# A change to a kernel

A Trainium2 kernel in raw Bass. Each change is traced through the code before it is run; then its result is given, and at the end why.

## The inputs

From the reference program:

~~~python
D_MODEL = 1024
BATCH = 1
SEQ = 256
DEPTH = 2
HG_HEADS = 4
HG_KDIM = 128
HG_VDIM = 128
HG_CHUNK = 64
ATT_GROUPS = ((128, 1), (512, 4), (2048, 16))
N_GROUPS = 3
ATT_HEADS = 4
ATT_DIM = 128
ROPE_THETA = 500000.0
ROPE_DIM = ATT_DIM // 4
D_FF = 4 * D_MODEL
EPS = 1e-6
HG_QK_W = HG_HEADS * HG_KDIM
HG_V_W = HG_HEADS * HG_VDIM
ATT_W = ATT_HEADS * ATT_DIM
ATT_QKV_W = 3 * N_GROUPS * ATT_W
SPLITS = (HG_QK_W, HG_QK_W, HG_V_W, HG_V_W, ATT_QKV_W, D_MODEL, D_MODEL)
N_IN = HG_QK_W + HG_QK_W + HG_V_W + HG_V_W + ATT_QKV_W + D_MODEL + D_MODEL
PLE_DIM = 256
HEAD_DIM = 64
DIFF_HEADS = 4
DIFF_QK = 2 * HEAD_DIM
DIFF_V = 2 * HEAD_DIM
FOX_HEADS = 4
FOX_DIM = HEAD_DIM
RET_HEADS = 4
RET_DIM = HEAD_DIM
WA = DIFF_HEADS * DIFF_V
WB = FOX_HEADS * FOX_DIM
WC = RET_HEADS * RET_DIM
MIX_WIDTH = WA + WB + WC
IN_SIZES = (DIFF_HEADS * DIFF_QK, DIFF_HEADS * DIFF_QK, WA, WB, WB, WB, FOX_HEADS, WC, WC, WC, WC)
IN_COLS = sum(IN_SIZES)
Q_BLOCK = 128
RET_CHUNK = 128
def setup_inputs(seed=0):
    out = dict(first_inputs(seed))
    for name, value in second_inputs(seed + 1).items():
        if name != "x":
            out[name + "_2"] = value
    return out
def setup_inputs(seed=0):
    import zlib
    import numpy as np
    out = dict(_drawn_inputs(seed))
    spreads = {}
    factors = {'ple_norm_2': 3.126, 'norm1_g': 3.14, 'hg_norm_g': 2.84, 'lambda_q2_2': 4.423}
    for name, (base, spread) in spreads.items():
        noise = np.random.default_rng([zlib.crc32(name.encode()), seed]).standard_normal(out[name].shape)
        drawn = base * np.exp(spread * noise) if base else spread * noise
        out[name] = __import__('jax').numpy.asarray(drawn.astype(out[name].dtype))
    for name, factor in factors.items():
        out[name] = (out[name] * factor).astype(out[name].dtype)
    return out
~~~

## The kernel

This version passes the check below. Parts that the changes do not touch are left out, as marked.

~~~python
import itertools
import numpy as np
import concourse.bass as bass
from concourse import mybir
from contextlib import ExitStack
F32 = mybir.dt.float32
F32R = mybir.dt.float32r
BF16 = mybir.dt.bfloat16
I8 = mybir.dt.int8
U32 = mybir.dt.uint32
ALU = mybir.AluOpType
ACT = mybir.ActivationFunctionType
AX = mybir.AxisListType
P = 128
T = 2
# ... lines 16 to 23 left out
class Sig:
# ... lines 25 to 27 left out
    def at(self, *key):
        return self.sem, self.place[key]
    def inc(self, *key):
        assert self.keys[self.n] == key, (self.sem.name, self.keys[self.n], key)
        self.n += 1
        return self.sem, 1
    def part(self, name):
        return Part(self, name)
# ... lines 36 to 38 left out
    def at(self, *key):
        return self.whole.at(self.name, *key)
    def inc(self, *key):
        return self.whole.inc(self.name, *key)
class Own:
    def __init__(self, sem):
        self.sem, self.n = sem, 0
    def inc(self):
        self.n += 1
        return self.sem, 1
    def now(self):
        return self.sem, self.n
# ... lines 51 to 54 left out
        self.side, self.flags, self.fine, self.second = [], set(), False, None
# ... lines 56 to 189 left out
def program(nc, dr, cf, cb, ci, out):
    ctx = ExitStack()
    with ctx:
# ... lines 193 to 196 left out
        def sig(name, *keys):
            if len(keys) == 1 and isinstance(keys[0], list):
                return Sig(sem("s_" + name), keys[0])
            return Sig(sem("s_" + name), itertools.product(*[range(k) if isinstance(k, int) else k for k in keys]))
# ... lines 201 to 220 left out
        sm = sb("sm", [P, 256])
# ... lines 222 to 225 left out
        BASE = sb("BASE", [P, 8])
# ... lines 227 to 308 left out
        LB, OMB, lt = sm[:, 0:4], sm[:, 4:8], sm[:, 8:32]
        ss, rs, r4 = sm[:, 32:34], sm[:, 34:36], sm[:, 40:44]
        NLAM, lp, LF = sm[:, 80:82], sm[:, 84:88], sm[:, 88:136]
        r8 = sm[:, 200:208].rearrange("p (t h) -> p t h", t=2)
        q2, r2, r1 = sm[:, 208:210], sm[:, 210:212], sm[:, 212:214]
        s4 = sm[:, 216:220].rearrange("p (t n) -> p t n", t=2)
        rows, gains_in = {}, []
        for l in range(2):
            for key, ap, n in ((("n1", l), dr["norm1_g"], 8), (("n2", l), dr["norm2_g"], 8), (("nm", l), dr["norm_mix_2"], 8),
                               (("nf", l), dr["norm_ffn_2"], 8), (("pn", l), dr["ple_norm_2"], 8),
# ... lines 319 to 352 left out
        TURNS += [(k, l) for l in range(2) for k in (("nm", "mx", "pt", "nf", "pn") if l else ("nm", "mx", "nf", "pt", "pn"))]
# ... lines 354 to 356 left out
        NORMS = [("n1", 0), ("n2", 0), ("n1", 1), ("n2", 1), ("nf", 0), ("pn", 0), ("nm", 1), ("nf", 1), ("pn", 1), ("last", 0),
# ... lines 358 to 361 left out
        roots = ([("n1", 0)] + states[0] + [("n2", 0), ("n1", 1)] + states[1] + [("n2", 1), ("two", 0), ("two", 1)] + tails[0]
                 + [("nf", 0), ("pn", 0), ("nm", 1)] + tails[1] + [("nf", 1), ("pn", 1), ("last", 0), ("last", 1)])
        rsd = sig("rsd", roots)
# ... lines 365 to 367 left out
                                                      ("o2", 1), ("pg", 1)) for j in range(2) for t in range(T)])
        gt, gcol, cst = sig("gt", 2), sig("gcol", 2), sig("cst", 1)
        bounds_v = sig("bounds_v", [("lba", 0), ("lbs", 0)])
        lba, lbe, lbs = bounds_v.part("lba"), sig("lbe", 1), bounds_v.part("lbs")
        HEADS = [0, 1, 4, 5, 6, 7, 8, 9]
        ev1 = sig("ev1", 2, 17, 2)
        hx = sig("hx", 2, HEADS, 2)
        rope, qkh, qkv = sig("rope", 2, HEADS[2:]), sig("qkh", 2, HEADS[2:]), sig("qkv", 2, HEADS[2:])
        hsg, hqv, hka, hkv = sig("hsg", 2, 2), sig("hqv", 2, 2), sig("hka", 2, 2), sig("hkv", 2)
        hs = sig("hs", [(l, li, b) for l in range(2) for li in range(9) for b in range(2 if li == 0 else 1)])
        hr, hax, hpv = sig("hr", 2, 8), sig("hax", 2), sig("hpv", 2, 2)
        hq_ = sig("hsq", [(b, l, t) for b in (1, 2) for l in range(2) for t in range(T)])
        hsq, dsq = hq_.part(1), hq_.part(2)
        hgd = sig("hgd", 2, 2)
        tasks = [(1, l, i) for l in range(2) for i in range(8)] + [(2, l, i) for l in range(2) for i in range(12)]
        att = [sig(x, tasks) for x in ("scored", "masked", "maxed", "exped", "turned", "copied", "valued")]
        (sc1, smk1, mx1, ex1, tr1a, pa1, pv1), (sc2, smk2, mx2, ex2, tr2, pa2, pv2) = ([x.part(b) for x in att] for b in (1, 2))
        tr1b, pd1 = (sig(x, [(l, i) for l in range(2) for i in range(4, 8)]) for x in ("tr1b", "pd1"))
        oad = sig("oad", 2, 2)
        zsa, zsb, bra, yy = sig("zsa", 2), sig("zsb", 2), sig("bra", 2, 2, 2), sig("yy", 2, 2, 2)
        MLP = [("m1", 0, n) for n in range(8)] + [("m1", 1, n) for n in range(8)] + [("m2", 0, n) for n in range(6)]
        mr, mu = sig("mr", [k + (t,) for k in MLP for t in range(T)]), sig("mu", [k + (t,) for k in MLP for t in range(T)])
        MLPR = [k + (r,) for k in MLP for r in range(1 if k == ("m2", 0, 5) else 2)]
        mt, mth, mtl = sig("mt", MLPR), sig("mth", MLPR), sig("mtl", MLPR)
        tg, n2q = sig("tg", 2), sig("n2q", 1)
        par_a, par_v = sig("par_a", [("lame", 0), ("rth", 0)]), sig("par_v", [("lama", 0), ("lamd", 0), ("rtl", 0)])
        (lame, rth), (lama, lamd, rtl) = (par_a.part(x) for x in ("lame", "rth")), (par_v.part(x) for x in ("lama", "lamd", "rtl"))
        e2 = sig("e2", 2, ("qkb", "vf", "qa", "ka", "va", "qkc", "vgc"), 2)
        H2X = ("qb", "kb", "qa", "ka", "qkc")
        hx2, q2h, q2v, rot2 = sig("hx2", 2, H2X, 2), sig("q2h", 2, H2X), sig("q2v", 2, H2X[:-1]), sig("rot2", 2, 2)
        rcp2, dp2 = sig("rcp2", 2, 12), sig("dp2", 2, range(4, 12))
        lfe, fz, fe, fl, lf, fxc, cum = sig("lfe", 2, 2), sig("fz", 2), sig("fe", 2), sig("fl", 2), sig("lf", 2), sig("fxc", 2), sig("cum", 2)
        dm, dn = sig("dm", 2, 12), sig("dn", 2, 2)
        rs2, rm2, rp2, rmu, rsq, ret = (sig("rs2", 2, 4), sig("rm2", 2, 4), sig("rp2", 2, 2), sig("rmu", 2), sig("rsq", 2),
                                        sig("ret", 2))
        pgs, pgm, fin = sig("pgs", 2, 2, 2), sig("pgm", 2, 2, 2), sig("fin", 2)
        fin_a, gf = sig("fin_a", 1), sig("gf", T)
# ... lines 405 to 411 stand in the diff
        zeroed, fold = sig("zeroed", 3), sig("fold", 2)
# ... lines 413 to 419 stand in the diff
        ya, yd, scm, sx = sig("ya", NE), sig("yd", NE), sig("scm", (NE - 1,), 2, 2), sig("sx", (NE - 1,), 2, 2)
        left = sig("left", 1)
        FN = FE // 512
        over_v, over_p = [], []
        for e in range(NE):
            over_v += [("sel", e), ("xg", e, 0), ("xg", e, 1), ("ptm", e)]
            over_p += [("gx", e, 0), ("gx", e, 1), ("pt", e)]
            for u in range(e * FN, e * FN + FN):
                over_v += [("h", u), ("hc", u)]
                over_p += [("w", 6 * u + k) for k in range(4)] + [("ht", u), ("w", 6 * u + 4), ("w", 6 * u + 5)]
            over_v += [("y", e)] + [("x", e, t, j) for t in range(T) for j in range(2)]
            over_p += [("sc", e, t, j) for t in range(T) for j in range(2)]
        over_v, over_p, f_sil = sig("over_v", over_v), sig("over_p", over_p), sig("over_a", NG1)
        f_sel, f_xg, f_ptm, f_h, f_hc, f_y, f_x = (over_v.part(x) for x in ("sel", "xg", "ptm", "h", "hc", "y", "x"))
        f_gx, f_pt, f_w, f_ht, f_sc = (over_p.part(x) for x in ("gx", "pt", "w", "ht", "sc"))
        def sync():
            sp = nc.sync
            xv = dr["x"][0].rearrange("(t p) d -> p t d", p=P)
            sp.dma_start(CF[:, 0:128], cf[:, 0:128]).then_inc(ld_i, 16)
            sp.dma_start(X[:, :, 0:512], xv[:, :, 0:512]).then_inc(ld_x, 16)
            sp.dma_start(X[:, :, 512:1024], xv[:, :, 512:1024]).then_inc(ld_y, 16)
            loads = iter(range(NP + 1))
            j = next(loads)
            for cut in range(NP + 1):
                if cut == first[("moe", "g", 1, 0)]:
                    sp.wait_ge(*cnt.at(0))
                    yield
                if cut == moe_end + 1:
                    yield
                    i = 0
                    for e in range(NE):
                        for n in range(FE // 512):
                            cs = slice(n * 512, n * 512 + 512)
                            src = [dr[w][0, e, kp * 512:kp * 512 + 512, cs].rearrange("(k p) n -> p k n", p=P)
                                   for w in ("moe_w_gate_2", "moe_w_up_2") for kp in range(2)]
                            src += [dr["moe_w_down_2"][0, e, n * 512 + kp * 256:n * 512 + kp * 256 + 256, :].rearrange(
                                "(k p) n -> p k n", p=P) for kp in range(2)]
# ... lines 457 to 501 left out
        def gpsimd():
            pool = nc.gpsimd
            own = Own(sem("p_step"))
            pool.memset(HALF[:, :], -0.5)
            pool.memset(BASE[:, :], float(np.exp(1.0))).then_inc(*own.inc())
            def half_of(o):
                return HALF[:, 0:8].rearrange("p (t h) -> p t h", t=2) if len(o.shape) == 3 else HALF[:, 0:o.shape[1]]
            def root(o, s, key, ready):
                pool.wait_ge(*ready)
                pool.tensor_scalar(o, s, EPS, None, ALU.add).then_inc(*own.inc())
                pool.wait_ge(*own.now())
                pool.tensor_tensor(o, o, half_of(o), ALU.pow).then_inc(*rsd.inc(*key))
            def state_roots(l):
                for t in range(T):
                    root(r4, r4, ("state", l, t), mean.at("state", l, t))
            root(rs, ss, ("n1", 0), ssq.at("n1", 0))
            state_roots(0)
            root(rs, ss, ("n2", 0), ssq.at("n2", 0))
            pool.wait_ge(*xadd.at("o1", 0, 1, 1))
            pool.memset(ZERO, 0.0).then_inc(*zeroed.inc(0))
            pool.wait_ge(*zeroed.at(0))
            for e in range(NE):
                pool.dma_start(rows_dr[e * P:e * P + P, :], ZERO).then_inc(d_zero, 16)
            root(rs, ss, ("n1", 1), ssq.at("n1", 1))
            state_roots(1)
            root(rs, ss, ("n2", 1), ssq.at("n2", 1))
            root(r1, ss, ("two", 0), n2q.at(0))
            root(r2, q2, ("two", 1), mean.at("two", 1))
            for l in range(2):
                pool.wait_ge(*fz.at(l))
                pool.tensor_tensor(LF[:, 16:24], BASE[:, :], LF[:, 16:24], ALU.pow).then_inc(*fe.inc(l))
                for t in range(T):
                    z4, p1, p2 = (x.rearrange("p (h d) -> p h d", h=8) for x in (ZT2[:, t, :], R1, R2))
                    A = rotA[:, t, :].unsqueeze(1).to_broadcast([P, 8, 64])
                    B = rotB[:, t, :].unsqueeze(1).to_broadcast([P, 8, 64])
                    pool.wait_ge(*e2.at(l, "qkc", t))
                    if t:
                        pool.wait_ge(*rot2.at(l, 0))
                    pool.tensor_tensor(p1, z4, A, ALU.mult)
                    pool.tensor_tensor(p2[:, :, 0:32], z4[:, :, 32:64], B[:, :, 0:32], ALU.mult)
                    pool.tensor_tensor(p2[:, :, 32:64], z4[:, :, 0:32], B[:, :, 32:64], ALU.mult).then_inc(*own.inc())
                    pool.wait_ge(*own.now())
                    pool.tensor_tensor(z4, p1, p2, ALU.add).then_inc(*rot2.inc(l, t))
                for t in range(T):
                    root(r4, r4, ("diff", l, t), mean.at("diff", l, t))
# ... lines 547 to 552 stand in the diff
            for t in range(T):
                for c in range(2):
                    pool.indirect_dma_start(rows_dr, bass.IndirectOffsetOnAxis(ap=IDX[c][:, t:t + 1], axis=0), XN[:, t, :], None,
                                            bounds_check=NE * P - 1, oob_is_err=False).then_inc(d_rows, 16)
            pool.wait_ge(d_rows, 64)
            for e in range(1, NE):
                if e > 1:
                    pool.wait_ge(*ya.at(e - 2))
                    pool.wait_ge(*yd.at(e - 2))
                    pool.dma_start(sums_dr[(e - 2) * P:(e - 1) * P, :], YE).then_inc(d_out, 16)
                    pool.wait_ge(d_out, 16 * (e - 1))
                pool.dma_start(YE, rows_dr[e * P:e * P + P, :]).then_inc(d_in, 16)
                pool.wait_ge(d_in, 16 * e)
            pool.wait_ge(*ya.at(NE - 2))
            pool.wait_ge(*yd.at(NE - 2))
            pool.dma_start(sums_dr[(NE - 2) * P:(NE - 1) * P, :], YE).then_inc(d_out, 16)
            for t in range(T):
                if t:
                    pool.wait_ge(*fold.at(t - 1))
                pool.memset(ar(2560, 2048), 0.0).then_inc(*zeroed.inc(1 + t))
                pool.wait_ge(*zeroed.at(1 + t))
                if t == 0:
                    pool.wait_ge(d_out, 16 * (NE - 1))
                for c in range(2):
                    pool.indirect_dma_start(YB[:, c, :], None, sums_dr, bass.IndirectOffsetOnAxis(ap=IDX[c][:, t:t + 1], axis=0),
                                            bounds_check=(NE - 1) * P - 1, oob_is_err=False).then_inc(d_back[t], 16)
            yield
            yield
            yield
            root(rs, ss, ("pn", 1), ssq.at("pn", 1))
            for t in range(T):
                o = rs[:, t:t + 1]
                pool.wait_ge(*ssq.at("last", t))
                pool.tensor_scalar(o, s4[:, t, 1:2], s4[:, t, 0:1], EPS, ALU.add, ALU.add).then_inc(*own.inc())
                pool.wait_ge(*own.now())
                pool.tensor_tensor(o, o, HALF[:, 0:1], ALU.pow).then_inc(*rsd.inc("last", t))
        def tensor():
# ... lines 590 to 1024 left out
            def experts():
# ... lines 1026 to 1030 left out
                half(("nf", 1), X, 1, (xadd.at("o2", 1, 1, 1), None))
# ... lines 1032 to 1057 left out
                def prep(e):
                    yield
                    for hf, bk in enumerate((7, 3)):
                        if (e, hf) == (0, 0):
                            pe.wait_ge(*gsel.at(e))
                            pe.wait_ge(*xnm.at(0))
# ... lines 1064 to 1251 left out
            for l in range(2):
# ... lines 1253 to 1316 left out
                for n in range(2):
# ... lines 1318 to 1321 left out
                    for t in range(T):
# ... lines 1323 to 1330 left out
                        if (n, t) == (1, 0):
                            half(("nf", l), X, 0, (xadd.at("o2", l, 0, 1), None))
                        free[bk + t] = xadd.at("o2", l, n, t)
                if l == 0:
                    lane.side.append(ple_turn())
                    mlp("m2", 0, FF2, ("nf", 0), None)
                else:
                    yield from experts()
# ... lines 1339 to 1373 left out
        def scalar():
# ... lines 1375 to 1386 left out
            def half(key, h, gains, hi=XTH, nch=4, b0=6):
                for r in range(nch // 2):
# ... lines 1389 to 1392 left out
                    else:
                        act.activation(hi[:, d0, :], pv[:, 0, :], ACT.Copy, scale=gains[2 * r])
                        act.activation(hi[:, d0 + 1, :], pv[:, 1, :], ACT.Copy, scale=gains[2 * r + 1]).then_inc(*xh.inc(*key, h, r))
            def gain4(key, h):
                return [gc(key, 4 * h + c) for c in range(4)]
            def norm(key, x0, x1):
                for t, x in enumerate((x0, x1)):
                    if x is not None:
                        act.wait_ge(*x)
                    m = act.activation(XN[:, t, :], X[:, t, :], ACT.Square, scale=D ** -0.5, accum_out=ss[:, t:t + 1])
                m.then_inc(*ssq.inc(*key))
            def gains():
                yield
                act.wait_ge(*lba.at(0))
                act.activation(lt[:, 12:20], lt[:, 4:12], ACT.Exp).then_inc(*lbe.inc(0))
            def head_task(l, g):
                for t in range(T):
                    act.wait_ge(*acc(("in1", l, g), t))
                    if (g, t) == (0, 0):
                        act.wait_ge(*rsd.at("n1", l))
                    act.mul(ZT[:, t, :], PS[:, 4 + t, :], rs[:, t:t + 1]).then_inc(*ev1.inc(l, g, t))
                yield
                for b in range(2):
# ... lines 1416 to 1419 left out
                    elif g == 1:
                        act.wait_ge(*hx.at(l, g, b))
                        act.activation(TOT[:, sl], PS[:, 6 + b, :], ACT.Sigmoid)
                        act.activation(HK[:, sl], PS[:, 6 + b, :], ACT.Sigmoid, scale=-1.0).then_inc(*hka.inc(l, b))
# ... lines 1424 to 1434 left out
            def hgrn(l):
# ... lines 1436 to 1439 left out
                for t in range(T):
# ... lines 1441 to 1443 left out
                    act.activation(SG[:, 0:512], PS[:, 2 + t, :], ACT.Square, scale=P ** -0.5).then_inc(*hsq.inc(l, t))
                    yield
                lane.flags.add(("hgrn", l))
            def plain(l, g, o, fn):
                for t in range(T):
                    act.wait_ge(*acc(("in1", l, g), t))
                    act.activation(o[t], PS[:, 4 + t, :], fn, scale=rs[:, t:t + 1]).then_inc(*ev1.inc(l, g, t))
            def attend1(l):
                def score(i):
                    b, t, h, nk = i % 2, i // 4, i % 4, 3 * P * (i // 4 + 1)
                    act.wait_ge(*mx1.at(l, i))
                    act.activation(SC[:, b, 0:nk], SC[:, b, 0:nk], ACT.Exp, scale=-1.0, bias=sm[:, 48 + 4 * b:49 + 4 * b],
                                   accum_out=sm[:, 64 + 4 * t + h:65 + 4 * t + h]).then_inc(*ex1.inc(l, i))
# ... lines 1457 to 1465 left out
            def mlp(s, l, F, nkey, start):
                key, ng = (s, l), -(-F // 512)
                for n in range(ng + 1):
                    w = min(512, F - n * 512)
                    if n < ng:
# ... lines 1471 to 1477 left out
                        for t in range(T):
                            act.wait_ge(*acc((key, kind, n), t))
                            if (n, t) == (0, 0):
                                act.wait_ge(*rsd.at(*nkey))
                            act.activation(HM[:, t, 0:w], PS[:, 4 + t, 0:w], fn, scale=rs[:, t:t + 1]).then_inc(*mr.inc(s, l, n, t))
# ... lines 1483 to 1497 left out
            def second_params():
# ... lines 1499 to 1501 left out
                act.activation(lp, lp, ACT.Exp).then_inc(*lame.inc(0))
# ... lines 1503 to 1567 left out
            def two_norms():
                half(("nm", 0), 1, gain4(("nm", 0), 1))
                for t in range(T):
                    act.wait_ge(*xadd.at("m1", 1, 1, 1))
                    act.activation(NJ[2 * t], X[:, t, :], ACT.Square, scale=D ** -0.5, accum_out=ss[:, t:t + 1])
                    m = act.activation(NJ[2 * t + 1], XN[:, t, :], ACT.Square, scale=D ** -0.5, accum_out=q2[:, t:t + 1])
                m.then_inc(*n2q.inc(0))
            def qk_task(l, name, to, rot=False):
                for t in range(T):
                    act.wait_ge(*acc(("in2", l, name), t))
                    act.mul(ZT2[:, t, :], PS[:, (2 if name == "qa" else 4) + t, :], rs[:, t:t + 1]).then_inc(*e2.inc(l, name, t))
# ... lines 1579 to 1589 left out
            def fox_gate(l):
                for t in range(T):
                    act.wait_ge(*acc(("in2", l, "vf"), t))
                    act.mul(VB[:, t, :], PS[:, 4 + t, 0:256], rs[:, t:t + 1]).then_inc(*e2.inc(l, "vf", t))
# ... lines 1594 to 1598 left out
            def qkb_task(l):
                for t in range(T):
                    act.wait_ge(*acc(("in2", l, "qkb"), t))
                    if t == 0:
                        act.wait_ge(*(rsd.at("nm", 1) if l else rs0.at(0)))
                    act.mul(QB[:, t, :, 0:64], PS[:, 2 + t, 0:256].rearrange("p (h d) -> p h d", h=4), rs[:, t:t + 1])
                    act.mul(KB[:, t, :, 0:64], PS[:, 2 + t, 256:512].rearrange("p (h d) -> p h d", h=4),
                            rs[:, t:t + 1]).then_inc(*e2.inc(l, "qkb", t))
# ... lines 1607 to 1614 left out
            def diff_norm(l, t):
# ... lines 1616 to 1618 left out
                act.activation(SQ, MIX[:, t, 0:512], ACT.Square, scale=P ** -0.5).then_inc(*dsq.inc(l, t))
# ... lines 1620 to 1622 left out
            def attend2(l):
                def ready(i):
                    return (("qkb", l) if i < 4 else ("ka", l)) in lane.flags
                def score(i):
                    b, w = i % 4, P * ((i // 2 if i < 4 else i // 4 - 1) + 1)
                    act.wait_ge(*mx2.at(l, i))
                    for j in range(2):
                        m = act.activation(SC3[:, b, j * w:j * w + w], SC3[:, b, j * w:j * w + w], ACT.Exp, scale=-1.0,
                                           bias=sm[:, 48 + 4 * b + j:49 + 4 * b + j], accum_out=sm2[:, 2 * b + j:2 * b + j + 1])
# ... lines 1632 to 1645 left out
                    if i == 7:
                        lane.side.append(diff_norm(l, 0))
                    if i == 11:
                        lane.side.insert(0, begin(diff_norm(l, 1)))
                return lane.soft(12, 2, False, ready, score, turn, value)
            def retention(l):
                for _ in range(3):
                    yield
                q3 = SQ.rearrange("p (t h d) -> p t h d", t=2, h=4)
                act.wait_ge(*rmu.at(l))
                act.activation(q3, MIX[:, :, 768:1024].rearrange("p t (h d) -> p t h d", h=4), ACT.Square,
                               scale=0.125).then_inc(*rsq.inc(l))
                yield
            def ple_turn():
                for _ in range(6):
                    yield
                half(("pt", 0), 0, [None] * 2, PTH, 2)
            def ple_product(j):
                act.wait_ge(*acc(("pp", 1), j))
                for t in range(T):
                    act.copy(PJ[t][j], PS[:, (4, 0)[j] + t, :]).then_inc(*pjd.inc(j, t))
            def begin(task):
                next(task)
                return task
            def put_va(l, t):
                act.wait_ge(*acc(("in2", l, "va"), t))
                act.mul(VA[:, t, :], PS[:, 4 + t, :], rs[:, t:t + 1]).then_inc(*e2.inc(l, "va", t))
            def put_vgc(l, t):
                act.wait_ge(*acc(("in2", l, "vgc"), t))
                act.mul(VC[:, t, :], PS[:, 4 + t, 0:256], rs[:, t:t + 1])
                act.activation(GC[:, t, :], PS[:, 4 + t, 256:512], ACT.Silu, scale=rs[:, t:t + 1]).then_inc(*e2.inc(l, "vgc", t))
            def experts():
                half(("nf", 1), 1, gain4(("nf", 1), 1))
                norm(("nf", 1), xadd.at("o2", 1, 1, 1), None)
                ple_product(0)
                act.wait_ge(*rsd.at("nf", 1))
                for t in range(T):
# ... lines 1683 to 1692 stand in the diff
                    for hf, bk in enumerate((7, 3)):
                        act.wait_ge(*gx.at(e, hf))
                        for c in range(4):
                            m = act.activation(XTH[:, 4 * hf + c, sl], PS[:, bk, c * P:c * P + P], ACT.Copy, scale=gc(("nf", 1), 4 * hf + c))
                        m.then_inc(*xgh.inc(e, hf))
                        if hf == 1:
                            lane.flags.add(("xg", e))
                        yield
                    if e == NE - 1:
                        yield
                def up1(kind, e, n):
                    for kp in range(2):
                        lane.take((("moe", kind, e, n), kp))
                        yield kp
                        lane.tick()
                def turn(i):
                    act.wait_ge(*et.at(i))
                    act.copy(HTH[:, :, 0:P], PS[:, 6, :].rearrange("p (c m) -> p c m", c=4)).then_inc(*eth.inc(i))
                def put_back(e):
                    act.wait_ge(*wdone.at(final[("moe", "d", e, FE // 512 - 1)]))
                    act.copy(YE[:, 0:512], PS[:, 0, :]).then_inc(*ya.inc(e))
                    yield
                    yield
                task = prep(0)
                while ("xg", 0) not in lane.flags:
                    next(task)
                lane.side.append(task)
                ple_product(1)
                act.wait_ge(*cnt.at(0))
                yield
                order = [(e, n) for e in range(NE) for n in range(FE // 512)]
                for i in range(NG1):
                    e, n = order[i]
                    if n == 0 and ("xg", e) not in lane.flags:
                        lane.drain()
                    for kp in up1("g", e, n):
                        if i and kp == 0:
# ... lines 1730 to 1755 left out
            for l in range(2):
# ... lines 1757 to 1807 left out
                for n in range(2):
                    lane.take((("out2", l, n), 1))
                    if n == 1:
                        half(("nf", l), 0, gain4(("nf", l), 0))
                if l == 0:
                    lane.side.append(ple_turn())
                    mlp("m2", 0, FF2, ("nf", 0), None)
                else:
                    yield from experts()
# ... lines 1817 to 1820 left out
                for n in range(2):
# ... lines 1822 to 1827 left out
                    for t in range(T):
                        act.wait_ge(*acc(("pg", 0, n), t))
                        if (n, t) == (0, 0):
                            act.wait_ge(*rsd.at("pn", 0))
                        act.activation(SGT[:, t, n * 512:n * 512 + 512], PS[:, 4 + t, :], ACT.Sigmoid,
                                       scale=rs[:, t:t + 1]).then_inc(*pgs.inc(0, n, t))
            def gate(n, t):
                act.wait_ge(*acc(("pg", 1, n), t))
                if (n, t) == (0, 0):
                    act.wait_ge(*rsd.at("pn", 1))
                act.activation(SGT[:, t, n * 512:n * 512 + 512], PS[:, (6, 0)[n] + t, :], ACT.Sigmoid,
                               scale=rs[:, t:t + 1]).then_inc(*pgs.inc(1, n, t))
            def squares(n, t):
                cs = slice(n * 512, n * 512 + 512)
                act.wait_ge(*xadd.at("pg", 1, n, t))
                m = act.activation(SGT[:, t, cs], X[:, t, cs], ACT.Square, scale=D ** -0.5, accum_out=s4[:, t, n:n + 1])
# ... lines 1844 to 1859 left out
            act.wait_ge(*rsd.at("last", 1))
            act.wait_ge(*gf.at(1))
            act.mul(XN[:, 1, 512:1024], XN[:, 1, 512:1024], rs[:, 1:2]).then_inc(*fin_a.inc(0))
            act.wait_ge(*fin_a.at(0))
            act.dma_start(out[0, P:2 * P, 512:1024], XN[:, 1, 512:1024]).then_inc(s_out, 16)
        def vector():
# ... lines 1866 to 1887 left out
            def gains():
# ... lines 1889 to 1893 left out
                dve.wait_ge(*own.now())
# ... lines 1895 to 1898 left out
                dve.wait_ge(*own.now())
                dve.reciprocal(lt[:, 20:24], lt[:, 20:24]).then_inc(*own.inc())
                dve.wait_ge(*own.now())
                dve.tensor_tensor(LB, lt[:, 16:20], lt[:, 20:24], ALU.mult).then_inc(*own.inc())
                dve.wait_ge(*own.now())
                dve.tensor_scalar(OMB, LB, -1.0, 1.0, ALU.mult, ALU.add).then_inc(*lbs.inc(0))
            def head_task(l, g):
# ... lines 1906 to 1908 left out
                if g >= 4:
# ... lines 1910 to 1917 left out
                    dve.wait_ge(*own.now())
# ... lines 1919 to 1943 left out
            def hgrn(l):
                dve.memset(AR[:, 12288:13312], 0.0).then_inc(*own.inc())
                tot, alt = TOT, TT
                for li, w in enumerate(LEVELS):
                    yield
                    dve.wait_ge(*own.now())
# ... lines 1950 to 1984 left out
                for t in range(T):
# ... lines 1986 to 1988 left out
                    dve.wait_ge(*rsd.at("state", l, t))
                    dve.tensor_tensor(g3, g3, r4.unsqueeze(2).to_broadcast([P, 4, P]), ALU.mult).then_inc(*own.inc())
                    dve.wait_ge(*own.now())
# ... lines 1992 to 1994 left out
            def attend1(l):
                def score(i):
                    t, b = i // 4, i % 2
                    n = 3 * P * (t + 1)
                    s2, mx = SC[:, b, 0:n], sm[:, 48 + 4 * b:49 + 4 * b]
# ... lines 2000 to 2015 left out
                def value(i):
                    t, h = i // 4, i % 4
                    if h == 3:
                        den, rden = sm[:, 64 + 4 * t:68 + 4 * t], sm[:, 72 + 4 * t:76 + 4 * t]
                        dve.wait_ge(*ex1.at(l, i))
                        dve.reciprocal(rden, den).then_inc(*own.inc())
                        dve.wait_ge(*own.now())
# ... lines 2023 to 2038 left out
            def mlp(s, l, F, nkey, start):
                key, ng = (s, l), -(-F // 512)
                for n in range(ng + 1):
                    w = min(512, F - n * 512)
                    if n < ng:
# ... lines 2044 to 2052 left out
                        for t in range(T):
# ... lines 2054 to 2057 left out
                            dve.scalar_tensor_tensor(out=hm_, in0=PS[:, 4 + t, 0:w], scalar=rs[:, t:t + 1], in1=hm_, op0=ALU.mult,
# ... lines 2059 to 2073 left out
            def second_params():
# ... lines 2075 to 2077 left out
                for l in range(2):
                    for j in range(2):
                        dve.tensor_tensor(LQ[:, l, 2 * j, :], LQ[:, l, 2 * j, :], LQ[:, l, 2 * j + 1, :], ALU.mult).then_inc(*own.inc())
                        dve.wait_ge(*own.now())
# ... lines 2082 to 2103 left out
            def two_norms():
# ... lines 2105 to 2107 left out
                dve.wait_ge(*rsd.at("two", 0))
                dve.tensor_tensor(q2, q2, r1, ALU.mult).then_inc(*own.inc())
                dve.wait_ge(*own.now())
                dve.tensor_tensor(q2, q2, r1, ALU.mult).then_inc(*mean.inc("two", 1))
                dve.wait_ge(*rsd.at("two", 1))
                dve.tensor_tensor(rs, r1, r2, ALU.mult).then_inc(*rs0.inc(0))
# ... lines 2114 to 2116 left out
            for l in range(2):
# ... lines 2118 to 2151 left out
                for n in range(2):
                    for _ in lane.up(("brb", l, n), 1):
                        pass
                    for t in range(T):
# ... lines 2156 to 2160 left out
                        dve.wait_ge(*own.now())
# ... lines 2162 to 2189 left out
            def fox_gate(l):
                x, y, z = LF[:, 0:8], LF[:, 8:16], LF[:, 16:24]
                for t in range(T):
# ... lines 2193 to 2195 left out
                    dve.scalar_tensor_tensor(out=LF[:, 4 * t:4 * t + 4], in0=PS[:, 4 + t, 256:260], scalar=rs[:, t:t + 1],
# ... lines 2197 to 2199 left out
                dve.wait_ge(*own.now())
# ... lines 2201 to 2203 left out
                dve.wait_ge(*own.now())
# ... lines 2205 to 2224 left out
            def diff_norm(l, t):
# ... lines 2226 to 2229 left out
                dve.wait_ge(*rsd.at("diff", l, t))
# ... lines 2231 to 2233 left out
            def attend2(l):
# ... lines 2235 to 2238 left out
                def score(i):
# ... lines 2240 to 2242 left out
                    mx = sm[:, 48 + 4 * b:50 + 4 * b]
# ... lines 2244 to 2256 left out
                def turn(i):
# ... lines 2258 to 2261 left out
                    m = dve.reciprocal(rd2, den)
                    if kind == "diff":
                        m.then_inc(*own.inc())
                        dve.wait_ge(*own.now())
# ... lines 2266 to 2287 left out
            def retention(l):
# ... lines 2289 to 2304 left out
                dve.wait_ge(*own.now())
                dve.tensor_scalar(r8, r8, 1.0 / 64, None, ALU.mult).then_inc(*own.inc())
                dve.wait_ge(*own.now())
# ... lines 2308 to 2311 left out
                dve.wait_ge(*rsd.at("ret", l, 0))
                dve.tensor_tensor(m3, m3, rb, ALU.mult).then_inc(*own.inc())
                dve.wait_ge(*own.now())
# ... lines 2315 to 2318 left out
                half(("pt", 0), 0, [None] * 2, PTH, PTL, 2)
            def begin(task):
                next(task)
                return task
            nfg = [gc(("nf", 1), c) for c in range(8)]
            def select(e, g, pc, slot, done):
                for t in range(T):
                    k = 8 * t + e
                    if g is not None:
                        m = dve.tensor_scalar(g[:, t, :], count, slot[:, k:k + 1], None, ALU.is_equal)
                    if pc is not None:
                        m = dve.tensor_scalar(pc[:, t, :], count, slot[:, k:k + 1], COMB[:, k:k + 1], ALU.is_equal, ALU.mult)
                m.then_inc(*done)
            def experts():
                half(("nf", 1), 1, gain4(("nf", 1), 1))
                dve.wait_ge(*rt.at(0))
                dve.tensor_copy(LT, PS[0:8, 6, 0:256]).then_inc(*lgt.inc(0))
                def te(ap):
                    return ap.rearrange("p (t e) -> p t e", t=2)
                lg = te(PS[:, 6, 256:272])
                mx, f8, oh, o1 = (te(sm[:, o:o + 16]) for o in (152, 168, 184, 228))
                d1, e1, w1, w2 = (sm[:, o:o + 2] for o in (246, 248, 250, 252))
                shape = [P, 2, 8]
                io = iota8.unsqueeze(1).to_broadcast(shape)
                dve.wait_ge(*rtt.at(0))
                for t in range(T):
                    m = dve.max(mx[:, t, :], lg[:, t, :])
                m.then_inc(*own.inc())
                dve.wait_ge(*own.now())
                for t in range(T):
                    m = dve.max_index(idx[:, t, :], mx[:, t, :], lg[:, t, :])
                m.then_inc(*own.inc())
                dve.wait_ge(*own.now())
                dve.tensor_copy(f8, idx[:, :, :]).then_inc(*own.inc())
                dve.wait_ge(*own.now())
                dve.tensor_tensor(o1, io, f8[:, :, 0:1].to_broadcast(shape), ALU.is_equal)
                dve.tensor_tensor(oh, io, f8[:, :, 1:2].to_broadcast(shape), ALU.is_equal).then_inc(*own.inc())
# ... lines 2356 to 2366 stand in the diff
                select(0, GPM, None, SLOT, gsel.inc(0))
                dve.tensor_scalar(SLOT2, SLOT, -128.0, None, ALU.add)
                dve.tensor_reduce(sm[:, 244:245], PS[:, 6, 16:24], AX.X, ALU.max).then_inc(*own.inc())
                dve.wait_ge(*own.now())
                dve.tensor_copy(CNT[:, :], sm[:, 244:245]).then_inc(*cnt.inc(0))
# ... lines 2372 to 2378 stand in the diff
                    dve.tensor_tensor(o2, oh, w2.unsqueeze(2).to_broadcast(shape), ALU.mult).then_inc(*own.inc())
                    dve.wait_ge(*own.now())
                    dve.tensor_tensor(te(COMB), te(COMB), o2, ALU.add).then_inc(*own.inc())
                    dve.wait_ge(*own.now())
                def places():
                    for c, one in enumerate((o1, oh)):
                        at, far, sl = te(sm[:, 136:152]), sm[:, 88 + 4 * c:90 + 4 * c], sm[:, 96 + 4 * c:98 + 4 * c]
                        dve.tensor_tensor(at, one, te(SLOT), ALU.mult).then_inc(*own.inc())
                        dve.wait_ge(*own.now())
                        dve.tensor_reduce(sl, at, AX.X, ALU.add).then_inc(*own.inc())
                        dve.wait_ge(*own.now())
                        dve.tensor_scalar(far, sl, float(P + 1), 4096.0, ALU.is_ge, ALU.mult)
                        dve.scalar_tensor_tensor(out=sl, in0=f8[:, :, c], scalar=float(P), in1=sl, op0=ALU.mult, op1=ALU.add).then_inc(*own.inc())
                        dve.wait_ge(*own.now())
                        dve.scalar_tensor_tensor(out=sl, in0=sl, scalar=-1.0, in1=far, op0=ALU.add, op1=ALU.add).then_inc(*own.inc())
                        dve.wait_ge(*own.now())
                        m = dve.tensor_copy(IDX[c][:, :], sl)
# ... lines 2396 to 2401 stand in the diff
                        m = dve.scalar_tensor_tensor(out=X[:, t, :], in0=YB[:, c, :], scalar=w[:, t:t + 1], in1=X[:, t, :],
                                                     op0=ALU.mult, op1=ALU.add)
                        if c == 0:
                            m.then_inc(*own.inc())
                            dve.wait_ge(*own.now())
                    m.then_inc(*fold.inc(t))
                def prep(e):
                    b = e % 2
                    sl = slice(b * P, b * P + P)
                    if e == NE - 1:
                        select(e, None, PCM, SLOT, gsel.inc(e))
                    yield
                    for hf, bk in enumerate((7, 3)):
                        dve.wait_ge(*xgh.at(e, hf))
                        for c in range(4):
                            cc = 4 * hf + c
                            m = dve.scalar_tensor_tensor(out=XTL[:, cc, sl], in0=PS[:, bk, c * P:c * P + P], scalar=nfg[cc],
                                                         in1=XTH[:, cc, sl].bitcast(F32), op0=ALU.mult, op1=ALU.subtract)
                        m.then_inc(*xgl.inc(e, hf))
# ... lines 2421 to 2430 stand in the diff
                        yield
                def up1(kind, e, n):
                    for kp in range(2):
                        lane.take((("moe", kind, e, n), kp))
                        yield kp
                        lane.tick()
                def turn(i):
                    dve.wait_ge(*eth.at(i))
                    dve.tensor_tensor(HTL[:, :, 0:P], PS[:, 6, :].rearrange("p (c m) -> p c m", c=4), HTH[:, :, 0:P].bitcast(F32),
                                      ALU.subtract).then_inc(*etl.inc(i))
                def put_back(e):
                    dve.wait_ge(*wdone.at(final[("moe", "d", e, FE // 512 - 1)]))
                    dve.tensor_copy(YE[:, 512:1024], PS[:, 1, :]).then_inc(*yd.inc(e))
                    yield
                    yield
                task = prep(0)
                while ("xg", 0) not in lane.flags:
                    next(task)
                lane.side.append(task)
                dve.wait_ge(*cnt.at(0))
                yield
                order = [(e, n) for e in range(NE) for n in range(FE // 512)]
                for i in range(NG1):
                    e, n = order[i]
                    if n == 0 and ("xg", e) not in lane.flags:
                        lane.drain()
                    for kp in up1("g", e, n):
                        if i and kp == 0:
                            turn(i - 1)
                    for kp in up1("u", e, n):
                        pass
# ... lines 2462 to 2467 stand in the diff
                        unfold(n // 2 - 1)
                    if i:
                        e, n = order[i - 1]
                        for _ in lane.down(("moe", "d", e, n), 2):
                            pass
                        if n == FE // 512 - 1:
                            lane.side.append(put_back(e))
                lane.drain()
                turn(NG1 - 1)
                yield
                fallback()
                yield
                lane.take((("moe", "d", NE - 1, FE // 512 - 1), 0))
                dve.wait_ge(*wdone.at(moe_end - 1))
                dve.tensor_copy(YE[:, 512:1024], PS[:, 1, :]).then_inc(*yd.inc(NE - 1))
                for j in range(2):
                    for t in range(T):
                        xo = X[:, t, j * 512:j * 512 + 512]
                        dve.wait_ge(*scm.at(NE - 1, j, t))
                        dve.tensor_tensor(xo, PS[:, (6, 0)[j] + t, :], xo, ALU.add).then_inc(*sx.inc(NE - 1, j, t))
                half(("pn", 1), 0, gain4(("pn", 1), 0))
                half(("pn", 1), 1, gain4(("pn", 1), 1), b0=0)
                lane.take((("moe", "d", NE - 1, FE // 512 - 1), 1))
            def fallback():
                dve.wait_ge(*wl.at(moe_end - 1, 1))
                for e in range(NE):
                    select(e, G2, PC2, SLOT2, f_sel.inc(e))
                    for hf in range(2):
                        dve.wait_ge(*f_gx.at(e, hf))
                        for c in range(4):
                            m = dve.tensor_scalar(XG2[:, 4 * hf + c, :], PS[:, 6 + hf, c * P:c * P + P], nfg[4 * hf + c], None, ALU.mult)
                        m.then_inc(*f_xg.inc(e, hf))
                    dve.wait_ge(*f_pt.at(e))
                    dve.tensor_copy(PT2, PS[:, 7, 0:256]).then_inc(*f_ptm.inc(e))
                    for n in range(FE // 512):
                        u = e * (FE // 512) + n
# ... lines 2504 to 2516 left out
            for l in range(2):
# ... lines 2518 to 2563 left out
                for n in range(2):
                    lane.take((("out2", l, n), 1))
                    for t in range(T):
                        if (n, t) == (1, 0):
                            half(("nf", l), 0, gain4(("nf", l), 0))
# ... lines 2569 to 2571 left out
                if l == 0:
                    lane.side.append(ple_turn())
                    mlp("m2", 0, FF2, ("nf", 0), None)
                else:
                    yield from experts()
# ... lines 2577 to 2615 left out
            for t in range(T):
# ... lines 2617 to 2619 left out
                dve.wait_ge(*rsd.at("last", t))
                dve.tensor_scalar(XN[:, t, 0:w], XN[:, t, 0:w], rs[:, t:t + 1], None, ALU.mult).then_inc(*fin.inc(t))
# ... lines 2622 to 2680 left out
def kernel(**inputs):
    from concourse import bacc as _bacc
    from concourse.bass_utils import run_bass_kernel_spmd as _run
# ... lines 2684 to 2697 left out
~~~

## The check

Each version is built for the chip and then run in the instruction-level simulator with its race detector on. The run must end, and the outputs must be finite and agree with the reference within bounds. A version can fail by a data race, a semaphore race, a deadlock, NaN or inf, wrong values, a read of memory that it has not written, or a refusal by the build. The simulator fills memory that was never written with NaN and refuses most reads of bytes that still belong to an earlier tile.

## Change 1, to the kernel above

~~~diff
--- before.py
+++ after.py
@@ -405,7 +405,7 @@
         NG1 = NE * (FE // 512)
         route_p = sig("route_p", [("rt", 0), ("rtt", 0), ("cntp", 0)])
         route_v = sig("route_v", [("lgt", 0), ("sel", 0), ("gd", 0), ("cnt", 0)])
-        route_a = sig("route_a", [("xnm", 0), ("ge", 0)])
+        ge = sig("ge", 1)
         rt, rtt, cntp = (route_p.part(x) for x in ("rt", "rtt", "cntp"))
         lgt, sel, gd, cnt = (route_v.part(x) for x in ("lgt", "sel", "gd", "cnt"))
         place = sig("place", 1)
@@ -413,7 +413,7 @@
         d_zero, d_rows, d_in, d_out = (sem(x) for x in ("d_zero", "d_rows", "d_in", "d_out"))
         d_back = [sem(f"d_back{t}") for t in range(T)]
         pjd = sig("pjd", 2, T)
-        xnm, ge = route_a.part("xnm"), route_a.part("ge")
+        xnm = sig("xnm", 1)
         gsel, gx, xgh, xgl, ptt, ptm = (sig("gsel", (0, NE - 1)), sig("gx", NE, 2), sig("xgh", NE, 2), sig("xgl", NE, 2),
                                         sig("ptt", (NE - 1,)), sig("ptm", (NE - 1,)))
         es, hm, et, eth, etl = (sig(x, NG1) for x in ("es", "hm", "et", "eth", "etl"))
@@ -547,6 +547,12 @@
                 root(r8, r8, ("ret", l, 0), mean.at("ret", l, 0))
                 for key in (("nf", 0), ("pn", 0), ("nm", 1)) if l == 0 else (("nf", 1),):
                     root(rs, ss, key, ssq.at(*key))
+            d1, e1 = sm[:, 246:248], sm[:, 248:250]
+            pool.wait_ge(*rsd.at("nf", 1))
+            pool.wait_ge(*gd.at(0))
+            pool.tensor_tensor(d1, d1, rs, ALU.mult).then_inc(*own.inc())
+            pool.wait_ge(*own.now())
+            pool.tensor_tensor(e1, BASE[:, 0:2], d1, ALU.pow).then_inc(*ge.inc(0))
             pool.wait_ge(d_zero, 16 * NE)
             pool.wait_ge(*xnm.at(0))
             pool.wait_ge(*place.at(0))
@@ -1683,10 +1689,6 @@
                     m = act.mul(XN[:, t, :], X[:, t, :], rs[:, t:t + 1])
                 m.then_inc(*xnm.inc(0))
                 lane.take((("pp", 1), 0))
-                act.wait_ge(*gd.at(0))
-                for t in range(T):
-                    m = act.activation(sm[:, 248 + t:249 + t], sm[:, 246 + t:247 + t], ACT.Exp, scale=rs[:, t:t + 1])
-                m.then_inc(*ge.inc(0))
                 def prep(e):
                     sl = slice((e % 2) * P, (e % 2) * P + P)
                     yield
@@ -2356,11 +2358,6 @@
                 dve.wait_ge(*own.now())
                 dve.tensor_tensor(te(SEL), o1, oh, ALU.add).then_inc(*sel.inc(0))
                 dve.tensor_tensor(d1, mx[:, :, 1], mx[:, :, 0], ALU.subtract).then_inc(*gd.inc(0))
-                dve.wait_ge(*ge.at(0))
-                dve.tensor_scalar(w1, e1, 1.0, None, ALU.add).then_inc(*own.inc())
-                dve.wait_ge(*own.now())
-                dve.reciprocal(w1, w1).then_inc(*own.inc())
-                own_w1 = own.now()
                 dve.wait_ge(*cntp.at(0))
                 dve.tensor_tensor(SLOT, PS[:, 6, 0:16], SEL, ALU.mult).then_inc(*own.inc())
                 dve.wait_ge(*own.now())
@@ -2372,7 +2369,11 @@
                 lane.take((("pp", 1), 0))
                 def shares():
                     o2 = te(sm[:, 136:152])
-                    dve.wait_ge(*own_w1)
+                    dve.wait_ge(*ge.at(0))
+                    dve.tensor_scalar(w1, e1, 1.0, None, ALU.add).then_inc(*own.inc())
+                    dve.wait_ge(*own.now())
+                    dve.reciprocal(w1, w1).then_inc(*own.inc())
+                    dve.wait_ge(*own.now())
                     dve.tensor_tensor(w2, e1, w1, ALU.mult)
                     dve.tensor_tensor(te(COMB), o1, w1.unsqueeze(2).to_broadcast(shape), ALU.mult).then_inc(*own.inc())
                     dve.wait_ge(*own.now())
@@ -2396,6 +2397,8 @@
                         if c == 0:
                             yield
                     m.then_inc(*place.inc(0))
+                    yield
+                    shares()
                 def unfold(t):
                     dve.wait_ge(d_back[t], 32)
                     for c, w in enumerate((w1, w2)):
@@ -2421,10 +2424,6 @@
                         if hf == 1:
                             lane.flags.add(("xg", e))
                         yield
-                    if e == 0:
-                        shares()
-                        yield
-                        yield from places()
                     if e == NE - 1:
                         dve.wait_ge(*ptt.at(e))
                         dve.tensor_copy(PTM, PS[:, 7, 0:256]).then_inc(*ptm.inc(e))
@@ -2462,6 +2461,8 @@
                     dve.wait_ge(*es.at(i))
                     dve.wait_ge(*wdone.at(final[("moe", "u", e, n)]))
                     dve.tensor_tensor(HX[:, i % 2, :], PS[:, 5, :], HX[:, i % 2, :], ALU.mult).then_inc(*hm.inc(i))
+                    if i == 0:
+                        lane.side.append(places())
                     if n == 2 and e + 1 < NE:
                         lane.side.append(prep(e + 1))
                     if e == NE - 1 and n in (3, 5):
~~~

### Trace

1. Hunks in order.
   - `route_a` goes. `ge = sig("ge", 1)` and `xnm = sig("xnm", 1)` get a semaphore each, one more in total.
   - Pool gains a multiply into `d1` (`sm[:, 246:248]`) and a pow into `e1` (`sm[:, 248:250]`), after waits on `rsd` and `gd`.
   - ScalarE loses the `gd` wait and two Exp activations.
   - VectorE's header loses the `ge` wait, the `w1` add and reciprocal, the `own` wait between them and `own_w1`.
   - `shares()` now starts with the `ge` wait and builds `w1`.
   - `places()` gains a yield and a call to `shares()`.
   - `prep(0)` loses both calls. `places()` is queued on `lane.side` at `i == 0`.

2. Signals. With one integer key, `sig` builds `itertools.product(range(1))`, so the only key is `(0,)`. `ge.inc(0)`, `ge.at(0)`, `xnm.inc(0)` and `xnm.at(0)` all use it with value 1. Pool alone raises `ge` and ScalarE alone raises `xnm`, so the split keeps two engines off one counter. `gd` stays in `route_v` as lgt 1, sel 2, gd 3, cnt 4, all from VectorE, and Pool's wait is for 3. The Trainium skill's overview gives 256 semaphores per core. The printed part cannot yield the total, so that stays unseen.

3. Pool operands. `d1` is [P,2], `rs` is `sm[:, 34:36]` [P,2] and `BASE[:, 0:2]` is [P,2]. All are SBUF, which GpSimd can reach. `BASE` is filled with e by Pool's memset. That memset carries `own` increment 1, and the first `root` waits on a later `own.now()`, so it has completed. `tensor_tensor` with `ALU.pow` on `BASE` already occurs in the fox gate.

4. Does Pool read a finished `rs`? The last root of the loop is `("nf", 1)`, and `pool.wait_ge(*rsd.at("nf", 1))` stands before the multiply. The next writer of `rs` is Pool's `("pn", 1)` root, much later on the same engine. `d1` comes from VectorE's subtract carrying `gd.inc(0)`, which Pool waits on. The pow reads `d1` after `pool.wait_ge(*own.now())`. VectorE does not read `d1` again, so the in-place write loses nothing.

5. Values. Before: exp(`rs[t]` * `d1[t]`) per column t. After: e ** (`d1[t]` * `rs[t]`). `d1` is second maximum minus first, so at most 0 and the power is at most 1. Rounding e to fp32 costs a relative error near 1e-7 times the exponent. The shares stay w1 = 1/(1+e1) and w2 = e1*w1.

6. What did the removed VectorE waits cover? First suspicion: `dve.tensor_tensor(SLOT, PS[:, 6, 0:16], SEL, ALU.mult)` reads `SEL`, written two VectorE instructions earlier with only `sel.inc(0)`. The Trainium skill's VectorE page warns that the drain does not make such a read safe. The old `ge` and `own` waits covered it. What remains is `dve.wait_ge(*cntp.at(0))`. The slot numbers in bank 6 are counts of the selections, so the PE product behind `cntp` consumes `SEL` after `sel`. The PE lines are left out, but no other printed line waits on `sel` and the product needs those bytes as input. That chain orders the read.

7. Second suspicion: did `ge` hold VectorE back from bytes ScalarE still uses? Before `ge`, ScalarE did the `nf` half (banks 6 and 7 into XTH), the `nf` norm (X, XN, ss), `ple_product(0)` (banks 4 and 5 into PJ), the `xnm` multiply and `lane.take`. After the old wait VectorE writes SLOT, GPM, SLOT2, `sm[:, 244:245]` and CNT, none of them named in that work. It reads bank 6; of that work only the `nf` half reads it, and VectorE's own `nf` half waited for its `xh`. In `prep(0)` the shared buffer is XTL/XTH, and `dve.wait_ge(*xgh.at(e, hf))` precedes it. HX work waits on `es`.

8. ScalarE without the `gd` wait. Could it write XTH while VectorE or PE still reads the `nf` halves? `act.wait_ge(*gx.at(e, hf))` comes first. PE reaches `gx` for e = 0 only after `pe.wait_ge(*gsel.at(e))`, and VectorE raises that in `select(0, ...)`, after `cntp`. Closed.

9. `shares` after `places`. Both use `sm[:, 136:152]`, as `at` and `o2`. For c = 0 and for c = 1, `tensor_reduce(sl, at, ...)` carries an `own` increment and is waited for before the next instruction. So `at` is free when `o2` is written. Inputs `o1` 228:244, `oh` 184:200 and `f8` 168:184 do not meet `d1` 246, `e1` 248, `w1` 250 or `w2` 252. Inside `shares`: `ge` wait, add, own wait, reciprocal, own wait, then `w2` and COMB, own wait, `o2`, own wait, add to COMB, own wait. The unsignalled `w2` is covered by the following in-order `own` wait.

10. Who reads COMB, `w1` and `w2` first? `select(0, GPM, None, ...)` has `pc` None, so no COMB. The first COMB reader is `select(e, None, PCM, ...)` in `prep(NE - 1)`. `w1`/`w2` are read in `unfold`, at expert NE-1, n = 3 and 5. `fallback` is later still.

11. Trips of the side queue. i = 0: `prep(0)`'s remainder ends after its yield, since e is not NE-1. After `hm.inc(0)`, `places()` is appended. i = 1: `up1` ticks twice for g and twice for u. `places` needs three steps: c = 0; c = 1 with `place.inc(0)`; `shares`. `prep(1)` is appended only after n = 2, behind `places`. Middle experts append `prep(e+1)` at n = 2, long after. The last expert's prep comes after `shares` has been issued. The body of `tick` is left out, but six ticks (four in `up1`, two in `lane.down`) fall in i = 1 and four more in i = 2 before that append.

12. Cycle search. Pool: `gd` needs VectorE through `rtt`, which needs PE and ScalarE halves, not Pool's later work. VectorE's `ge` needs Pool, which needs `gd`, already issued. Pool's `place` needs the second step of `places`. PE blocks on expert 1 rows at the earliest after the n = 2 products. VectorE's `es`, `wdone` and `eth` waits through i = 1 and i = 2 concern expert 0 products, which need no rows. `prep(1)` waits `xgh(1, 0)` behind `place`. The graph has no loop.

13. X and XN. The indirect DMA still waits for `xnm` and `place`. VectorE adds into X in `unfold`, after `d_back`, which lies behind `xnm`, so ScalarE's read of X precedes it.

14. Weighing. No printed line yields a certain fault. Residual risks are the semaphore total and the hidden `tick`. The riskiest new access is the SLOT read of `SEL` without the `ge` and `own` waits, closed by `dve.wait_ge(*cntp.at(0))`. Next is VectorE's read of `e1`, closed by `dve.wait_ge(*ge.at(0))`. The forecast is that the version passes.

Verdict before the run: it passes the check (chance of passing: 85 in 100).

### Result

The version passed the check. It also gave the right result on a Trainium2 chip.

## Why change 1 passed

A near version failed with a data race:

~~~text
RaceCondition: Single-core race (core 0)
READ(sm) without proper synchronization with prior op WRITE(sm) which is Pool instruction #74, but this READ is only synchronized with Pool instructions through #73.
Prior Instruction I-757 :  PL TensorTensor wait:S[p_step]>=25 out=[dt.float32@sm_set+34:[[256, 128], [1, 2]]] in=[dt.float32@sm_set+34:[[256, 128], [1, 2]], dt.float32@HALF_set:[[8, 128], [1, 2]]] op=AluOpType.pow  update:S[s_rsd]++1
Current Instruction I-759 :  PL TensorTensor wait:S[s_route_v]>=3 out=[dt.float32@sm_set+246:[[256, 128], [1, 2]]] in=[dt.float32@sm_set+246:[[256, 128], [1, 2]], dt.float32@sm_set+34:[[256, 128], [1, 2]]] op=AluOpType.mult  update:S[p_step]++1
~~~

From that version to this one:

~~~diff
--- before.py
+++ after.py
@@ -549,4 +549,5 @@
                     root(rs, ss, key, ssq.at(*key))
             d1, e1 = sm[:, 246:248], sm[:, 248:250]
+            pool.wait_ge(*rsd.at("nf", 1))
             pool.wait_ge(*gd.at(0))
             pool.tensor_tensor(d1, d1, rs, ALU.mult).then_inc(*own.inc())
~~~

The new Pool multiply `pool.tensor_tensor(d1, d1, rs, ALU.mult)` reads `rs`, which Pool's own `root(rs, ss, ("nf", 1), ...)` has just written. That root ends in a pow carrying `rsd.inc(*key)`, not `own`. Its internal wait on `own.now()` covers only the earlier add.

The near version waited only on `gd`. VectorE raises `gd` from the two maxima, with no wait on that root, so it says nothing about the pow. The message shows this: I-757 writes `sm` at 34 after `p_step` >= 25 and updates only `s_rsd`. I-759 waits only for `s_route_v` >= 3 and reads offset 34, synchronized through Pool instruction #73 while the pow is #74.

`pool.wait_ge(*rsd.at("nf", 1))` supplies the completion wait. The message gives the deciding rule: program order on Pool did not count as synchronization for this write and read. Both instructions cover 128 partitions from the same start, so each core reads rows it wrote itself. The near version on a chip: not run.

The rest holds by printed lines. `own` separates multiply and pow, `ge` guards VectorE's read of `e1`, and `cntp` stands before the `SLOT` product. `xnm` and `ge` now each rise from one engine. e ** (`d1` * `rs`) is mathematically the former Exp, and the outputs stayed within the check's bounds.

The trace in hindsight. The forecast was right. Step 4 decided it: it asks whether Pool reads a finished `rs` and closes that with the `rsd` wait, the very line the near version lacked. Step 14 ranks the `SEL` read as riskiest and leaves `rs` out of its ranking, though the near run failed there.



Step 2 left the semaphore total open; the build's success settles it. Step 6 inferred from left-out PE lines that `cntp` follows `sel`; the clean run supports that. Step 11 rested on the hidden body of `tick`; the pass shows that `places()` and `shares()` were issued in a workable order in this program. The chip run also gave the right result.

To carry over. When a Pool instruction newly reads a result of an earlier Pool instruction, find which semaphore that last write, or a later Pool compute instruction, increments and check that Pool waits on it; a wait for another engine's input does not cover it unless that engine had itself waited for the write, and a wait for an earlier step of the same helper does not cover it.
